# A change to a kernel

A Trainium2 kernel in raw Bass. Each change is traced through the code before it is run; then its result is given, and at the end why.

## The inputs

From the reference program:

~~~python
D_MODEL = 1024
BATCH = 1
SEQ = 256
DEPTH = 2
N_MIXERS = 3
D_FF = 2816
N_SUB = 3
EPS = 1e-6
A_HEADS = 8
A_DK = D_MODEL // A_HEADS
A_DV = D_MODEL // A_HEADS
A_CHUNK = 64
B_HEADS = 8
B_DH = D_MODEL // (2 * B_HEADS)
B_ROT = B_DH // 4
ROPE_THETA = 500000.0
Q_BLOCK = 128
C_WIDTH = 3
N_A = (DEPTH + 2) // N_MIXERS
N_B = (DEPTH + 1) // N_MIXERS
N_C = DEPTH // N_MIXERS
HEAD_DIM = 64
NSA_HEADS = 8
NSA_KV_GROUPS = 2
NSA_HPG = NSA_HEADS // NSA_KV_GROUPS
NSA_WIDTH = NSA_HEADS * HEAD_DIM
KV_WIDTH = NSA_KV_GROUPS * HEAD_DIM
CMP_BLOCK = 32
CMP_STRIDE = 16
CMP_HIDDEN = 128
SEL_BLOCK = 64
SEL_TOPK = 16
WINDOW = 512
GM_GROUPS = 8
GM_CHUNK = 128
GM_WIDTH = GM_GROUPS * HEAD_DIM
N_BRANCH = 2
ROPE_THETA_2 = 10000.0
NEG = -1e30
FORCE = 1e4
IN_SIZES = [NSA_WIDTH, 6 * KV_WIDTH, 3 * NSA_HEADS, 2 * GM_WIDTH, D_MODEL, D_MODEL]
IN_WIDTH = sum(IN_SIZES)
IN_SPLITS = np.cumsum(IN_SIZES)[:-1].tolist()
_drawn_inputs = setup_inputs
def setup_inputs(seed=0):
    out = dict(first_inputs(seed))
    for name, value in second_inputs(seed + 1).items():
        if name != "x":
            out[name + "_2"] = value
    return out
def setup_inputs(seed=0):
    import zlib
    import numpy as np
    out = dict(_drawn_inputs(seed))
    spreads = {}
    factors = {'a_onorm': 4.339,
     'b_qk_g': 5.111,
     'b_subln': 54.256,
     'cmp_pe_2': 52.242,
     'gm_ln_g_2': 61.268,
     'gm_ln_b_2': 69.567,
     'gm_bs_2': 46.308,
     'cmp_w1_2': 3.975,
     'cmp_w2_2': 3.597,
     'ffn_w_in_2': 3.253,
     'ffn_w_out_2': 3.278}
    for name, (base, spread) in spreads.items():
        noise = np.random.default_rng([zlib.crc32(name.encode()), seed]).standard_normal(out[name].shape)
        drawn = base * np.exp(spread * noise) if base else spread * noise
        out[name] = __import__('jax').numpy.asarray(drawn.astype(out[name].dtype))
    for name, factor in factors.items():
        out[name] = (out[name] * factor).astype(out[name].dtype)
    return out
~~~

## The kernel

This version passes the check below. Parts that the changes do not touch are left out, as marked.

~~~python
import math
from contextlib import ExitStack
import concourse.bass as bass
from concourse import mybir
F32 = mybir.dt.float32
F32R = mybir.dt.float32r
I32 = mybir.dt.int32
ACT = mybir.ActivationFunctionType
ALU = mybir.AluOpType
AX = mybir.AxisListType.X
P = 128
S = 256
NT = S // P
D = 1024
# ... lines 15 to 26 left out
NCMP = (S - 32) // 16 + 1
# ... lines 28 to 32 left out
C_ID = 0
# ... lines 34 to 61 left out
    def next(self, sem, by=1):
        name = label(sem)
        self.n[name] = self.n.get(name, 0) + by
        per = self.per.get(name, 0) if self.i is not None else 0
        return self.i * per + self.n[name] if per else self.n[name]
    def enter(self, i, per):
        self.i, self.per, self.before = i, {label(s): k for s, k in per}, dict(self.n)
# ... lines 69 to 78 left out
def build(nc, T, out, upto=99):
    with ExitStack() as ctx:
        def sb(name, shape, dt=F32):
            return ctx.enter_context(nc.sbuf_tensor(name, shape, dt))
        def sem(name):
            return ctx.enter_context(nc.semaphore(name))
        PY = ctx.enter_context(nc.psum_tensor("PY", [P, 4, 512], F32))
        GU = ctx.enter_context(nc.psum_tensor("GU", [P, 2, 512], F32))
        TM = ctx.enter_context(nc.psum_tensor("TM", [P, 2, 512], F32))
        PYt = PY[:, :, :].rearrange("p b (d s) -> p (b d) s", d=2)
# ... lines 89 to 93 left out
        xn = sb("xn", [P, NT, D])
        xH = sb("xH", [P, ND, S], F32R)
        xL = sb("xL", [P, ND, S], F32R)
        lastH = sb("lastH", [P, PIECE], F32R)
        lastL = sb("lastL", [P, PIECE], F32R)
        hH = sb("hH", [P, 2, S], F32R)
        hL = sb("hL", [P, 2, S], F32R)
# ... lines 101 to 103 left out
        M = sb("M", [P, ARENA])
# ... lines 105 to 136 left out
        PT = PY[:, :, :].rearrange("p (t b) (d s) -> p t (b d) s", t=NT, s=P)
        xH2 = xH[:, :, :].rearrange("p (b d) s -> p b (d s)", d=2)
        xL2 = xL[:, :, :].rearrange("p (b d) s -> p b (d s)", d=2)
        ident = cst[:, C_ID:C_ID + P]
# ... lines 141 to 151 left out
        qT = M[:, 2 * D:4 * D].rearrange("p (h s) -> p h s", s=S)
        kT = M[:, 4 * D:6 * D].rearrange("p (h s) -> p h s", s=S)
        vB = M[:, 6 * D:8 * D].rearrange("p (t n) -> p t n", t=NT)
        p_ = [M[:, n * D:(n + 1) * D].rearrange("p (m s) -> p m s", s=S) for n in (8, 9)]
        a_ = [M[:, (20 + n) * 512:(21 + n) * 512].rearrange("p (h s) -> p h s", s=S) for n in range(2)]
        aT = [M[:, (22 + n) * 512:(23 + n) * 512] for n in range(2)]
        rot = M[:, 24 * 512:25 * 512].rearrange("p (n t g d) -> p n t g d", n=4, t=NT, g=8)
        on_ = [M[:, n * D:(n + 1) * D] for n in range(NT)]
        v2_ = M[:, 0:512].rearrange("p (b t n) -> p b t n", b=2, t=NT)
        qT2 = M[:, 512:1536].rearrange("p (h s) -> p h s", s=S)
# ... lines 162 to 171 left out
        a2_ = [M[:, n:n + D].rearrange("p (m s) -> p m s", s=S) for n in (3072, 4096)]
# ... lines 173 to 178 left out
        cd_ = xn[:, 0, :].rearrange("p (t m c n) -> p t m c n", t=NT, m=4, c=2)
        qr_ = xn[:, 1, :].rearrange("p (t n) -> p t n", t=NT)
# ... lines 181 to 193 left out
        st8 = sb("st8", [P, 4, 32])
        GUf = GU[:, :, :].rearrange("p b n -> p (b n)")
        PAf = PY[:, 0:2, :].rearrange("p b n -> p (b n)")
        PBf = PY[:, 2:4, :].rearrange("p b n -> p (b n)")
        PAb, PBb = PY[:, 0:2, :], PY[:, 2:4, :]
# ... lines 199 to 241 left out
        s_readA = sem("s_readA")
# ... lines 243 to 249 left out
        s_o = sem("s_o")
        s_sq = sem("s_sq")
# ... lines 252 to 279 left out
        s_on = sem("s_on")
        s_ot = sem("s_ot")
# ... lines 282 to 293 left out
        def _(sp):
# ... lines 295 to 363 left out
            def ffn(l, j):
# ... lines 365 to 387 left out
                elif turns:
# ... lines 389 to 396 left out
            sp.dma_start(ident, T["table"][:, C_ID:C_ID + P]).then_inc(s_const, 16)
# ... lines 398 to 402 left out
            for l, j in PHASES:
                if j != 1:
                    ffn(l, j)
                elif l < 2:
# ... lines 407 to 421 left out
        def _(act):
            t = Tally(done=RING)
            def cut(words=PIECE, early=0):
                slot, to = t.next("piece") % RING, t.next("weights") % RING
                act.wait_ge(s_raw[slot], t.next(s_raw[slot], 32))
                act.wait_ge(s_eaten, t.next(s_eaten) - early)
                act.activation(wH[:, to, 0:words], raw[:, slot, 0:words], ACT.Copy).then_inc(s_high, 1)
# ... lines 429 to 435 left out
            def squares(i, first=False):
                if first and i == 0:
                    act.wait_ge(s_in, 16)
                for h in range(2):
# ... lines 440 to 443 left out
                    ins = act.activation(xn[:, i, half], x[:, i, half], ACT.Square, scale=1.0 / 32,
# ... lines 445 to 540 left out
            def head_norm(src, dst):
                act.wait_ge(s_o, t.next(s_o))
                act.activation(dst, src, ACT.Square).then_inc(s_sq, 1)
            def head_root(n):
                act.wait_ge(s_hvar, t.next(s_hvar))
                act.activation(st8[:, 1, 0:n], st8[:, 0, 0:n], ACT.Sqrt).then_inc(s_hsd, 1)
            def evacuate(dst, src, func=ACT.Copy):
                act.wait_ge(s_eaten, t.next("done", 2))
                act.activation(dst, src, func).then_inc(s_readA, 1)
# ... lines 550 to 552 left out
            def high_out(dst, src):
                act.wait_ge(s_ot, t.next(s_ot))
# ... lines 555 to 561 left out
            def query(grp):
                act.wait_ge(s_eaten, t.next("done", 2))
                act.activation(query_[grp], GUf, ACT.Silu).then_inc(s_sigq, 1)
            def hgrn():
# ... lines 566 to 582 left out
                head_norm(GUf, keys_[0])
                evacuate(g_[:, :, 0:512], PY[:, 0:2, :], ACT.Silu)
# ... lines 585 to 587 left out
                evacuate(v_[:, :, 512:D], PY[:, 0:2, :])
                cut()
                cut()
                high_out(xH[:, 0:4, :].rearrange("p d s -> p (d s)"), GUf)
                evacuate(g_[:, :, 512:D], PY[:, 0:2, :], ACT.Silu)
                cut()
                root_table()
                head_norm(GUf, keys_[1])
                head_root(8)
                cut()
                high_out(xH[:, 4:8, :].rearrange("p d s -> p (d s)"), TMf)
                t.next("done", 4)
            def high_group(grp):
                act.wait_ge(s_ot, t.next(s_ot))
                act.activation(xH[:, 4 * grp:4 * grp + 4, :].rearrange("p (b d) s -> p b (d s)", d=2),
                               TM[:, :, :] if grp else PAb, ACT.Identity, scale=subln).then_inc(s_xh, 1)
            def exponentials(u, width, into=None):
                act.wait_ge(s_max, t.next(s_max))
                for m in range(4):
                    ins = act.activation(p_[u % 2][:, m, 0:width], p_[u % 2][:, m, 0:width], ACT.Exp,
                                         bias=stu[:, u % 2, m:m + 1], accum_out=stu[:, u % 2, 4 + m:5 + m] if into is None else into[:, m:m + 1])
                ins.then_inc(s_exp, 1)
            def weights_out(u, width):
                act.wait_ge(s_at, t.next(s_at))
                act.activation(aT[u % 2][:, 0:width], TM[:, u % 2, 0:width], ACT.Copy).then_inc(s_aT, 1)
            def diff():
                norm(1, 1, "ffn")
                cut()
                act.wait_ge(s_trig, 1)
                act.activation(lam[:, 2:4], lam[:, 0:2], ACT.Exp)
                act.activation(ang[:, :, :, :].rearrange("p a t n -> p (a t n)"),
                               ang[:, :, :, :].rearrange("p a t n -> p (a t n)"), ACT.Sin).then_inc(s_trigd, 1)
                for c in range(4):
                    act.wait_ge(s_eaten, t.next("done", 2))
                    act.activation(sq_.rearrange("p (b n) -> p b n", b=2), PAb if c % 2 else GU[:, :, :],
                                   ACT.Square).then_inc(s_sq, 1)
                    head_root(16)
                    cut()
                    cut()
                    if c == 3:
                        exponentials(0, P, sums[:, 0:4])
                    act.wait_ge(s_ot, t.next(s_ot))
                    first = 4 * (c // 2)
                    dst = (kT if c % 2 else qT)[:, first:first + 4, :].rearrange("p h s -> p (h s)")
                    act.activation(dst, TMf, ACT.Copy).then_inc(s_aT, 1)
                evacuate(vB[:, :, 0:512], GU[:, :, :])
# ... lines 634 to 661 stand in the diff
            def nsa(l):
                norm(l, 1, "ffn")
                cut()
                cut(4 * 280)
                cut(4 * 280)
                act.wait_ge(s_ot, t.next(s_ot))
                src = TMf.rearrange("p (j g q n two) -> p j two n g q", j=2, g=2, q=16, two=2)
                for j in range(2):
                    for two in range(2):
                        r = slice(64 * two, 64 * two + 64)
                        ins = act.activation(cT_[r, j, :, 0:32].rearrange("p n (g q) -> p n g q", g=2),
                                             src[r, j, two], ACT.Copy)
                ins.then_inc(s_aT, 1)
                cut()
                cut()
                act.wait_ge(s_eaten, t.next("done", 6))
                act.activation(gates.rearrange("p t h c b -> p t (h c b)"), GU[:, :, 256:280],
                               ACT.Sigmoid).then_inc(s_gate, 1)
                turned(qT2.rearrange("p h s -> p (h s)"), TMf)
                act.wait_ge(s_cmp, t.next(s_cmp))
                t.next(s_cmp, 3)
                for k in range(2):
                    chained(act.activation(pec[:, k:k + 1], PY[:, 2, 64 * k + 32:64 * k + 33], ACT.Copy))
                hidden_ = lambda k: PY[:, 2, 64 * k:64 * k + 32].rearrange("p (g n) -> p g n", g=2)[:, :, 0:NCMP]
                act.activation(hc_[:, 0:2 * NCMP].rearrange("p (g n) -> p g n", g=2), hidden_(0), ACT.Silu,
                               bias=pec[:, 0:1])
                for c in range(2):
                    ins = act.activation(hcv_[:, :, c, :], hidden_(1), ACT.Silu, bias=pec[:, 1:2])
                ins.then_inc(s_hc, 1)
                cut()
                cut()
                evacuate(vg_, PY[:, 0:2, :], ACT.Gelu_apprx_tanh)
                act.wait_ge(s_bnv, t.next(s_bnv))
                act.activation(mv_[:, :, 1], mv_[:, :, 1], ACT.Sqrt).then_inc(s_bns, 1)
                turned(kT2.rearrange("p b g s -> p (b g s)"), TMf)
                cut()
                cut()
                evacuate(u_, GU[:, :, :], ACT.Gelu_apprx_tanh)
                cut()
                act.wait_ge(s_cx, t.next(s_cx))
                act.activation(pcf, pcf, ACT.Exp).then_inc(s_ce, 1)
                exponentials(0, P)
                cut()
                turned(xn[0:32 + NCMP, 0, :], TMf[0:32 + NCMP])
                turned(yT, GUf)
                gates_out = {0: sg_[0][:, :, 0:512], 2: sg_[0][:, :, 512:D], 4: sg_[1][:, :, 0:512],
                             6: sg_[1][:, :, 512:D]}
                for u in range(8):
# ... lines 710 to 716 left out
                    if u == 6:
                        act.wait_ge(s_eaten, t.next("done", 2))
                        act.activation(xH[:, 4:8, :].rearrange("p d s -> p (d s)"), yT, ACT.Copy).then_inc(s_xh, 1)
                        act.activation(gates_out[u], PY[:, 0:2, :], ACT.Sigmoid).then_inc(s_readA, 1)
                    elif u in gates_out:
                        evacuate(gates_out[u], PY[:, 0:2, :], ACT.Sigmoid)
                    if u < 7:
                        cut()
                act.wait_ge(s_o, t.next(s_o, 2))
                act.activation(xH[:, 0:4, :].rearrange("p d s -> p (d s)"), GUf, ACT.Copy).then_inc(s_xh, 1)
# ... lines 727 to 739 left out
            for l, j in PHASES:
# ... lines 741 to 746 left out
                elif l == 0:
                    hgrn()
                elif l == 1:
# ... lines 750 to 758 left out
        def _(dve):
# ... lines 760 to 763 left out
            def cut(words=PIECE):
                slot, to = t.next("piece") % RING, t.next("weights") % RING
                dve.wait_ge(s_high, t.next(s_high))
                dve.tensor_tensor(wL[:, to, 0:words], raw[:, slot, 0:words], wH[:, to, 0:words],
                                  ALU.subtract).then_inc(s_split, 1)
# ... lines 769 to 816 left out
            def output(i, h):
                half = slice(h * 512, (h + 1) * 512)
                chained(dve.tensor_tensor(xn[:, i, half], PY[:, 2 * i + h, :], gB[:, half], ALU.mult))
                dve.tensor_tensor(x[:, i, half], x[:, i, half], xn[:, i, half], ALU.add
# ... lines 821 to 837 left out
            def scaled_identity(i):
                dve.tensor_scalar(diag[:, i, :], ident, rstd[:, i:i + 1], None, ALU.mult).then_inc(s_xn, 1)
# ... lines 840 to 935 left out
            def head_rstd(groups, width, sq):
                dve.wait_ge(s_sq, t.next(s_sq))
                chained(dve.tensor_reduce(st8[:, 2, 0:groups], sq, AX, ALU.add))
                dve.tensor_scalar(st8[:, 0, 0:groups], st8[:, 2, 0:groups], 1.0 / width, EPS,
                                  ALU.mult, ALU.add).then_inc(s_hvar, 1)
                dve.wait_ge(s_hsd, t.next(s_hsd))
                chained(dve.reciprocal(st8[:, 3, 0:groups], st8[:, 1, 0:groups]))
                return st8[:, 3, 0:groups]
# ... lines 944 to 953 left out
            def sweep(grp, n):
# ... lines 955 to 957 left out
                shape = [P, 4 * S // (2 * m), m]
# ... lines 959 to 964 left out
            def select(grp, n):
                src = (TMf if (9 * grp + n) % 2 else PBf).rearrange("p (h s) -> p h s", s=P)
                if n == 0:
                    ins = dve.tensor_tensor(att, src, bc(ident.unsqueeze(1), [P, 8, P]), ALU.mult)
                elif n < 8:
# ... lines 970 to 984 left out
            def by_head(a):
                return a.rearrange("p (g n) -> p g n", n=P)
            def square_sums(grp):
                dve.wait_ge(s_sq, t.next(s_sq))
                chained(dve.tensor_reduce(st8[:, 2, 0:8], by_head(keys_[grp]), AX, ALU.add))
                dve.tensor_scalar(st8[:, 0, 0:8], st8[:, 2, 0:8], 1.0 / P, EPS, ALU.mult, ALU.add).then_inc(s_hvar, 1)
            def normed(grp):
                dve.wait_ge(s_hsd, t.next(s_hsd))
                chained(dve.reciprocal(st8[:, 3, 0:8], st8[:, 1, 0:8]))
                chained(dve.tensor_tensor(by_head(swept_[grp]), by_head(GUf), bc(st8[:, 3, 0:8].unsqueeze(2), [P, 8, P]),
                                          ALU.mult))
            def weighed(grp):
                o = by_head(swept_[grp])
                chained(dve.tensor_tensor(o, o, bc(vb[:, 0:P].unsqueeze(1), [P, 8, P]), ALU.mult))
                o = swept_[grp].rearrange("p (t n) -> p t n", t=NT)
                dve.tensor_tensor(o, o, g_[:, :, grp * 512:(grp + 1) * 512], ALU.mult).then_inc(s_on, 1)
            def hgrn():
# ... lines 1002 to 1026 left out
                dve.wait_ge(s_o, t.next(s_o))
# ... lines 1028 to 1042 left out
                low_out(xL[:, 0:4, :].rearrange("p d s -> p (d s)"), GUf, xH[:, 0:4, :].rearrange("p d s -> p (d s)"))
# ... lines 1044 to 1050 left out
                t.next(s_o)
                t.next(s_ot, 2)
                t.next(s_on, 2)
                t.next(s_readA, 4)
            def low_group(grp):
                dve.wait_ge(s_xh, t.next(s_xh))
                d = slice(4 * grp, 4 * grp + 4)
                dve.scalar_tensor_tensor(xL[:, d, :].rearrange("p (b d) s -> p b (d s)", d=2),
                                         TM[:, :, :] if grp else PAb, subln,
                                         xH[:, d, :].rearrange("p (b d) s -> p b (d s)", d=2),
                                         ALU.mult, ALU.subtract).then_inc(s_xl, 1)
# ... lines 1062 to 1088 left out
            def mask_and_max(u, tile, banks):
                dve.wait_ge(s_score, t.next(s_score))
                dst, width = p_[u % 2], P * (tile + 1)
                for m in range(4):
                    ins = dve.tensor_tensor_reduce(dst[:, m, 0:width], banks[:, m // 2, m % 2 * S:m % 2 * S + width],
# ... lines 1094 to 1106 left out
                for h in range(2):
                    ins = dve.scalar_tensor_tensor(a_[u % 2][:, h, 0:width], p_[u % 2][:, 2 + h, 0:width],
                                                   stt[:, 12 + h:13 + h], p_[u % 2][:, h, 0:width],
                                                   ALU.mult, ALU.add)
                ins.then_inc(s_a, 1)
            def rotate(x1, x2, cos, sin, y1, y2, tmp):
                dve.tensor_tensor(tmp[0], x1, cos, ALU.mult)
                dve.tensor_tensor(tmp[1], x2, sin, ALU.mult)
                dve.tensor_tensor(tmp[2], x2, cos, ALU.mult)
                chained(dve.tensor_tensor(tmp[3], x1, sin, ALU.mult))
                dve.tensor_tensor(y1, tmp[0], tmp[1], ALU.subtract)
                return dve.tensor_tensor(y2, tmp[2], tmp[3], ALU.add)
            def diff():
                cut()
                lambda_last()
                qk3 = qk_.rearrange("p (b g n) -> p b g n", b=2, n=64)
                q16 = qk_.rearrange("p (g n) -> p g n", n=64)
                q4 = qk_.rearrange("p (t g n) -> p t g n", t=NT, n=64)
                shape = [P, NT, 8, 8]
                for c in range(4):
                    banks = PAb if c % 2 else GU[:, :, :]
                    if c:
                        dve.wait_ge(s_ot, t.next(s_ot))
                    rstd_8 = head_rstd(16, 64, sq_.rearrange("p (g n) -> p g n", n=64))
                    chained(dve.tensor_tensor(qk3, banks.rearrange("p b (g n) -> p b g n", n=64),
                                              bc(rstd_8.rearrange("p (b g) -> p b g", b=2).unsqueeze(3),
                                                 [P, NT, 8, 64]), ALU.mult))
                    dve.sem_inc(s_readD, 1)
                    g = vb2[:, c % 2 * 64:(c % 2 + 1) * 64]
                    chained(dve.tensor_tensor(q16, q16, bc(g.unsqueeze(1), [P, 16, 64]), ALU.mult))
                    rotate(q4[:, :, :, 0:8], q4[:, :, :, 8:16], bc(ang[:, 1, :, :].unsqueeze(2), shape),
                           bc(ang[:, 0, :, :].unsqueeze(2), shape), q4[:, :, :, 0:8], q4[:, :, :, 8:16],
                           [rot[:, n] for n in range(4)]).then_inc(s_on, 1)
                    cut()
                    cut()
                t.next(s_ot)
                mask_and_max(0, 0, PBb)
                for u in range(8):
                    if u < 7:
                        if u:
                            dve.wait_ge(s_a, t.next(s_a))
                        mask_and_max(u + 1, (u + 1) % 2, PBb)
# ... lines 1149 to 1162 stand in the diff
                t.next(s_ot, 2)
                t.next(s_on, 6)
                t.next(s_readA)
            def keys_rotated(src, branch):
                x4 = src.rearrange("p t (g n) -> p t g n", g=2)
                shape, d = [P, NT, 2, 32], kd_[:, branch]
                tmp = [rt_[:, n * P:(n + 1) * P].rearrange("p (t g n) -> p t g n", t=NT, g=2) for n in range(4)]
                chained(rotate(x4[:, :, :, 0:32], x4[:, :, :, 32:64], bc(cos2.unsqueeze(2), shape),
                               bc(sin2.unsqueeze(2), shape), d[:, :, :, 0, 0:32], d[:, :, :, 0, 32:64], tmp))
                return dve.tensor_copy(d[:, :, :, 1, :], d[:, :, :, 0, :])
            def gated(u, tile):
                width, stt = P * (tile + 1), stu[:, u % 2, :]
                g, b = u // 2 % 2, u % 2
                dve.wait_ge(s_exp, t.next(s_exp))
                chained(dve.reciprocal(stt[:, 8:12], stt[:, 4:8]))
                gate = gates[:, tile, 2 * g:2 * g + 2, :, 1 + b].rearrange("p h c -> p c h")
                pairs = lambda a: a.rearrange("p (c h) -> p c h", c=2)
                chained(dve.tensor_tensor(pairs(stt[:, 12:16]), pairs(stt[:, 8:12]), gate, ALU.mult))
                if u > 1:
                    dve.wait_ge(s_at, t.next(s_at))
                for m in range(4):
                    ins = dve.tensor_scalar(a2_[u % 2][:, m, 0:width], p_[u % 2][:, m, 0:width],
                                            stt[:, 12 + m:13 + m], None, ALU.mult)
                ins.then_inc(s_a, 1)
            def nsa(l):
                cut()
                dve.wait_ge(s_eaten, t.next("done", 2))
                for i in range(NT):
                    dve.tensor_copy(cd_[:, i], bc(GU[:, i, 0:256].rearrange("p (m n) -> p m n", n=64).unsqueeze(2),
                                                  [P, 4, 2, 64]))
                dve.tensor_copy(cT_[:, :, :, 32:34].rearrange("p j n h -> p j h n"),
                                peT[:, (l - 2) * 32:(l - 1) * 32].rearrange("p (j h n) -> p j h n", j=2, h=2))
                dve.tensor_copy(v2_[:, 0], GU[:, :, 384:512])
                keys_rotated(GU[:, :, 256:384], 0).then_inc(s_on, 1)
                dve.wait_ge(s_on, t.next(s_on))
                dve.sem_inc(s_readD, 1)
                cut(4 * 280)
                cut(4 * 280)
                dve.wait_ge(s_eaten, t.next("done", 2))
                for i in range(NT):
                    x3 = PY[:, i, :].rearrange("p (h n) -> p h n", n=64)
                    y3 = qr_[:, i, :].rearrange("p (h n) -> p h n", n=64)
                    tmp = [rt_[:, n * S:(n + 1) * S].rearrange("p (h n) -> p h n", n=32) for n in range(4)]
# ... lines 1206 to 1209 left out
                ins.then_inc(s_on, 1)
                dve.wait_ge(s_on, t.next(s_on))
# ... lines 1212 to 1217 left out
                keys_rotated(GU[:, :, 0:128], 1).then_inc(s_on, 1)
                dve.wait_ge(s_on, t.next(s_on))
# ... lines 1220 to 1223 left out
                kv = PY[0:NCMP, 3, 0:256].rearrange("p (m n) -> p m n", n=64)
                for c in range(2):
                    r = slice(32 * c, 32 * c + NCMP)
                    dve.tensor_copy(vcb[r, :, c * 64:(c + 1) * 64],
                                    PY[r, 3, 128:256].rearrange("p (g n) -> p g n", n=64))
# ... lines 1229 to 1237 left out
                dve.wait_ge(s_readA, t.next(s_readA))
# ... lines 1239 to 1244 left out
                dve.tensor_copy(kcT[:, :, 0:NCMP], PY[:, 2, 0:32].rearrange("p (g n) -> p g n", g=2)[:, :, 0:NCMP]
# ... lines 1246 to 1265 left out
                spread = lambda k: bc(st8[:, k, 0:16].unsqueeze(2), [P, 16, NCMP])
                chained(dve.tensor_reduce(st8[:, 0, 0:16], pcf, AX, ALU.max))
                dve.tensor_tensor(pcf, pcf, spread(0), ALU.subtract).then_inc(s_cx, 1)
                mask_and_max(0, 0, PY[:, 2:4, :])
                dve.wait_ge(s_ce, t.next(s_ce))
                chained(dve.tensor_reduce(st8[:, 1, 0:16], pcf, AX, ALU.add))
                chained(dve.reciprocal(st8[:, 2, 0:16], st8[:, 1, 0:16]))
                chained(dve.tensor_tensor(st8[:, 3, 0:16], st8[:, 2, 0:16],
# ... lines 1274 to 1280 left out
                dve.wait_ge(s_sv, t.next(s_sv))
                y4, u4 = (a.rearrange("p t (g n) -> p t g n", n=64) for a in (y_, u_))
                p4 = GUf.rearrange("p (g t n) -> p t g n", t=NT, n=64)
                at = 2 * ND + 12 * ND + (l - 2) * 8
                chained(dve.tensor_tensor(y4, p4, bc(cols[:, at:at + 8].unsqueeze(1).unsqueeze(3), [P, NT, 8, 64]),
                                          ALU.add))
                dve.tensor_tensor(y4, y4, u4, ALU.mult).then_inc(s_yb, 1)
                for u in range(8):
                    gated(u, u // 4)
                    if u < 7:
                        mask_and_max(u + 1, (u + 1) // 4, PY[:, 2:4, :])
                        cut()
                t.next(s_at, 2)
                low_out(xL[:, 4:8, :].rearrange("p d s -> p (d s)"), yT, xH[:, 4:8, :].rearrange("p d s -> p (d s)"))
                cut()
                def second(h):
                    for i in range(NT):
                        chained(dve.tensor_tensor(y_[:, i, :], PY[:, 2 * i + 1 - h, :],
                                                  sg_[1][:, i, h * 512:(h + 1) * 512], ALU.mult))
                def merged(h):
                    cols_h = slice(h * 512, (h + 1) * 512)
                    chained(dve.tensor_tensor(xn[:, :, cols_h], (TM if h else GU)[:, :, :], sg_[0][:, :, cols_h],
                                              ALU.mult))
                    dve.tensor_tensor(xn[:, :, cols_h], xn[:, :, cols_h], y_, ALU.add).then_inc(s_merged, 1)
                def low_half(h, src):
                    d = slice(4 * h, 4 * h + 4)
                    low_out(xL[:, d, :].rearrange("p d s -> p (d s)"), src, xH[:, d, :].rearrange("p d s -> p (d s)"))
                dve.wait_ge(s_eaten, t.next("done", 13))
                second(1)
                low_half(0, GUf)
                cut()
                cut()
                dve.wait_ge(s_eaten, t.next("done", 2))
                merged(1)
                dve.wait_ge(s_merged, t.next(s_merged))
                second(0)
                low_half(1, TMf)
                cut()
                dve.wait_ge(s_eaten, t.next("done", 1))
                merged(0)
                cut()
                low_half(0, TMf)
# ... lines 1323 to 1329 stand in the diff
                chained(dve.reciprocal(inv.rearrange("p (t q n) -> p t q n", t=NT, q=2), given))
                chained(dve.tensor_tensor(inv2, inv, inv, ALU.mult))
                dve.wait_ge(s_sq, t.next(s_sq))
# ... lines 1333 to 1338 stand in the diff
                chained(dve.tensor_tensor(factor, factor, inv, ALU.mult))
                if grp == 0:
                    dve.wait_ge(s_readA, t.next(s_readA, 3))
                dve.tensor_tensor(by_head(on_[grp]), by_head(GUf if grp else on_[0]),
                                  bc(factor.unsqueeze(2), [P, 8, P]), ALU.mult).then_inc(s_on, 1)
            chained(dve.memset(hcv[:, :, :], 0.0))
            chained(dve.memset(vcb[:, :, :], 0.0))
            chained(dve.memset(pcs[:, :], 0.0))
            dve.memset(ones[:, :], 1.0).then_inc(s_ones, 1)
            dve.sem_inc(s_split, RING)
            dve.sem_inc(s_adafree, ADA_RING)
            t.next(s_adafree, ADA_RING)
            dve.wait_ge(s_cs, 1)
            dve.wait_ge(s_const, N_CONST * 16)
            for c in range(ADA_FIRST):
                start_products(0)
                start_products(1)
                ada_store(c, s_startfree, 2 * c + 2)
                if c > 1:
                    root(c - 2)
                    scaled_identity(c - 2)
            before, pieces = None, 0
            for l, j in PHASES:
                if before is None:
                    cut()
                if before != "ffn":
                    cut()
                boundary(l, j, before, pieces)
                if j != 1:
                    ffn(l, j)
                elif l == 0:
                    hgrn()
                elif l == 1:
                    diff()
                else:
                    nsa(l)
                before = "mixer" if j == 1 else "ffn"
                pieces = 3 * NF if j != 1 else PIECES[l] - (22 if l > 1 else 0)
            outputs_0(before)
            if len(PHASES) == 12:
                dve.wait_ge(s_late, 16 * (N_LATE + 1))
                fg = ln_.rearrange("p a n -> p (a n)")
# ... lines 1381 to 1388 left out
        def _(pe):
# ... lines 1390 to 1426 left out
            def turn_hidden():
                for i in range(NT):
                    for f in range(2):
                        ins = pe.transpose(TM[:, 0, f * S + i * P:f * S + (i + 1) * P],
                                           sh[:, 1, i, f * P:(f + 1) * P], ident)
                ins.then_inc(s_ht, 1)
            def down_tile(i, slot, first):
                for f in range(2):
                    a = slice(i * P, (i + 1) * P)
                    halves = [slice(f * D + h * 512, f * D + (h + 1) * 512) for h in range(2)]
                    ins = times_three([PY[:, 2 * i + h, :] for h in range(2)], hH[:, f, a], hL[:, f, a],
# ... lines 1438 to 1446 left out
            def down_last(i):
                a = slice(i * P, (i + 1) * P)
                for h in range(2):
                    for f in range(2):
                        b = slice(f * D + h * 512, f * D + (h + 1) * 512)
                        ins = times_three([PY[:, 2 * i + h, :]], hHt[:, f, :] if i else hH[:, f, a],
# ... lines 1453 to 1455 left out
            def turn_tile(i):
                for f in range(2):
                    ins = pe.transpose(TM[:, 0, f * S + i * P:f * S + (i + 1) * P], sh[:, 1, i, f * P:(f + 1) * P], ident)
                ins.then_inc(s_ht, 1)
            def ffn(l, j):
# ... lines 1461 to 1485 left out
                pe.transpose(TM[0:rows, 1, 0:P], gcol[:, 0:rows], ident).then_inc(s_gt, 1)
# ... lines 1487 to 1520 left out
            def channel_part(banks, q, slot, ks):
                for k in ks:
                    d = 4 * q + k
                    for n in range(4):
                        w = slice(k * 512 + n * P, k * 512 + (n + 1) * P)
                        o = banks[:, n * S:(n + 1) * S]
# ... lines 1527 to 1536 left out
            def project(q, h, tiles=(0, ND - 1)):
                by_token([PY[:, 2 * i + h, :] for i in range(NT)], q, 512, tiles)
            def project_last(q, tiles=(0, ND - 1)):
                slots = [t.next("piece") % RING for _ in range(2)]
                for i in range(NT):
                    for h in range(2):
                        if i == 0:
                            pe.wait_ge(s_split, t.next(s_split))
                        token_tile(PY[:, 2 * i + h, :], q, slots[h], i, 512, tiles).then_inc(s_eaten if i else s_y, 1)
# ... lines 1546 to 1561 left out
            def attend(grp):
# ... lines 1563 to 1568 left out
                ins.then_inc(s_o, 1)
            def turn_heads(grp, dst):
                pe.wait_ge(s_on, t.next(s_on))
                for h in range(4):
                    for i in range(NT):
                        ins = pe.transpose(dst[:, h * S + i * P:h * S + (i + 1) * P],
                                           swept_[grp][:, i * 512 + h * P:i * 512 + (h + 1) * P], ident)
                ins.then_inc(s_ot, 1)
            def hgrn():
                norm_and_first()
                B = [PY[:, i, :] for i in range(NT)]
# ... lines 1580 to 1585 left out
                pe.wait_ge(s_readA, t.next(s_readA))
                by_channel(GUf, 0)
                by_channel(GUf, 1)
# ... lines 1589 to 1598 left out
                channel_part(GUf, 0, slot, (0, 1))
                gram(0, 3)
                channel_part(GUf, 0, slot, (2, 3)).then_inc(s_eaten, 1)
                gram(0, 4)
                slot = open_piece()
                channel_part(GUf, 1, slot, (0, 1))
                gram(0, 5)
                channel_part(GUf, 1, slot, (2, 3)).then_inc(s_eaten, 1)
# ... lines 1607 to 1620 left out
                pe.wait_ge(s_readA, t.next(s_readA))
# ... lines 1622 to 1631 left out
                pe.wait_ge(s_readA, t.next(s_readA))
# ... lines 1633 to 1637 left out
                turn_heads(0, GUf)
# ... lines 1639 to 1644 left out
                pe.wait_ge(s_readA, t.next(s_readA))
# ... lines 1646 to 1650 left out
            def scores(u, tile, keys, heads, queries, banks):
                if u:
                    pe.wait_ge(s_scored, t.next(s_scored))
                for n, h in enumerate(heads):
                    for c in range(2):
                        r = slice(c * 64, (c + 1) * 64)
                        ins = pe.matmul(banks[:, c, n * S:n * S + P * (tile + 1)], queries[r, h, tile * P:(tile + 1) * P],
                                        keys(h)[r, 0:P * (tile + 1)], start=True, stop=True)
                ins.then_inc(s_score, 1)
            def turn_weights(u, tile, maps):
                pe.wait_ge(s_a, t.next(s_a))
                for h in range(2):
                    for k in range(tile + 1):
                        n = h * (tile + 1) + k
                        ins = pe.transpose(TM[:, u % 2, n * P:(n + 1) * P], a_[u % 2][:, h, k * P:(k + 1) * P], ident)
                ins.then_inc(s_at, 1)
            def diff():
                norm_and_first()
                A, B = [GU[:, i, :] for i in range(NT)], [PY[:, i, :] for i in range(NT)]
                keys = lambda h: kT[:, h, :]
                heads = lambda u: (u // 2 * 2, u // 2 * 2 + 1)
                following = lambda u: scores(u, u % 2, keys, heads(u), qT, PBb)
                for c in range(1, 5):
                    if c > 1:
                        pe.wait_ge(s_readD, t.next(s_readD))
                    for q in range(2):
                        if c == 4 and q == 1:
                            following(0)
                        by_token(B if c % 2 else A, q)
                    turn_chunk(c - 1)
                slots = [t.next("piece") % RING for _ in range(2)]
                def value_half(part, q, i):
                    cols_v = slice(part * S, (part + 1) * S)
                    for k in range(4):
                        d = 4 * q + k
                        a, b = slice(i * P, (i + 1) * P), slice(k * 512 + part * S, k * 512 + (part + 1) * S)
                        ins = times_three([B[i][:, cols_v]], xH[:, d, a], xL[:, d, a], [wH[:, slots[q], b]],
                                          [wL[:, slots[q], b]], d == 0, d == ND - 1)
                    return ins
                for u in range(8):
                    tile, first = u % 2, 4 * (u // 4)
                    if u == 0:
                        following(1)
                        pe.wait_ge(s_aT, t.next(s_aT))
                    turn_weights(u, tile, 2)
                    if u < 6:
                        following(u + 2)
                    if u == 0:
                        pe.wait_ge(s_readD, t.next(s_readD))
                    if u < 4:
                        if u % 2 == 0:
                            pe.wait_ge(s_split, t.next(s_split))
                        ins = value_half(0, u // 2, u % 2)
                        if u == 3:
                            ins.then_inc(s_half, 1)
                    elif u < 6:
                        if u == 4:
# ... lines 1708 to 1726 stand in the diff
                        for k in range(tile + 1):
                            m = n * (tile + 1) + k
                            ins = pe.matmul(GU[:, tile, (h - first) * P:(h - first + 1) * P],
                                            aT[u % 2][:, m * P:(m + 1) * P],
# ... lines 1731 to 1736 stand in the diff
                    for i in range(NT):
                        ins = pe.transpose(TMf[:, h * S + i * P:h * S + (i + 1) * P],
                                           on_[1][:, i * 512 + h * P:i * 512 + (h + 1) * P], ident)
                ins.then_inc(s_ot, 1)
                pe.wait_ge(s_xl, t.next(s_xl))
                project_last(1)
            def turn_chunk(c):
                if c > 3:
                    return
                pe.wait_ge(s_on, t.next(s_on))
                if c:
                    pe.wait_ge(s_aT, t.next(s_aT))
                for h in range(4):
                    for i in range(NT):
                        ins = pe.transpose(TMf[:, h * S + i * P:h * S + (i + 1) * P],
                                           qk_[:, i * 512 + h * P:i * 512 + (h + 1) * P], ident)
                ins.then_inc(s_ot, 1)
            def turn_tiles(dst, src):
                for d in range(4):
                    for i in range(NT):
                        ins = pe.transpose(dst[:, d * S + i * P:d * S + (i + 1) * P], src(i, d), ident)
                ins.then_inc(s_ot, 1)
            def nsa(l):
                norm_and_first()
                A, B = [GU[:, i, :] for i in range(NT)], [PY[:, i, :] for i in range(NT)]
                def chunk(banks, width=512):
                    for q in range(2):
                        by_token([b[:, 0:width] for b in banks], q, width)
                chunk(B)
                pe.wait_ge(s_on, t.next(s_on))
                turn_tiles(TMf, lambda i, m: cd_[:, i, m].rearrange("p c n -> p (c n)"))
                pe.wait_ge(s_readD, t.next(s_readD))
                chunk(A, width=280)
                pe.wait_ge(s_on, t.next(s_on))
                pe.wait_ge(s_aT, t.next(s_aT))
                turn_tiles(TMf, lambda i, h: qr_[:, i, h * P:(h + 1) * P])
                pe.wait_ge(s_w1, 48 * (l - 1))
                for j in range(2):
                    for n in range(16):
                        w = w1_[j][:, n * P:(n + 1) * P]
                        ins = pe.matmul(PY[:, 2, 64 * j:64 * j + 33], w, cT_[:, j, n % 8, n // 8:n // 8 + 33],
                                        start=(n == 0), stop=(n == 15))
# ... lines 1779 to 1782 left out
                for j in range(2):
                    for g in range(2):
# ... lines 1785 to 1787 left out
                        ins = pe.matmul(PY[0:rows, 3, m * 64:(m + 1) * 64], given, w2_[:, j, :], start=True, stop=True)
                ins.then_inc(s_cmp, 1)
                pe.wait_ge(s_on, t.next(s_on))
# ... lines 1791 to 1795 left out
                for g in range(2):
                    ins = pe.transpose(PY[:, 2, g * 16:g * 16 + NCMP],
                                       kcd[0:NCMP, g].rearrange("p c n -> p (c n)"), ident[0:NCMP, 0:NCMP])
# ... lines 1799 to 1812 left out
                following = lambda u: scores(u, u // 4, keys(u), pairs(u), qT2, PY[:, 2:4, :])
                following(0)
                pe.wait_ge(s_readA, t.next(s_readA))
# ... lines 1816 to 1818 left out
                pe.wait_ge(s_readA, t.next(s_readA))
# ... lines 1820 to 1824 left out
                for h in range(4):
                    for i in range(NT):
                        at = (4 * i + h) * 64
                        ins = pe.transpose(TMf[0:32 + NCMP, h * S + i * P:h * S + (i + 1) * P],
                                           pcs[:, at:at + 32 + NCMP], ident)
                ins.then_inc(s_ot, 1)
# ... lines 1831 to 1834 left out
                turn_tiles(GUf, lambda i, d: y_[:, i, d * P:(d + 1) * P])
                def compressed_out():
                    pe.wait_ge(s_aT, t.next(s_aT))
                    for g in range(2):
                        pe.matmul(GU[:, g, :], vcb[0:32 + NCMP, g, :], xn[0:32 + NCMP, 0, g * 512:(g + 1) * 512],
                                  start=True, stop=False, skip_group_check=True)
                for u in range(8):
# ... lines 1842 to 1847 left out
                    for m in range(4):
                        for k in range(tile + 1):
                            dst = TMf[:, (2 * m + k) * P:(2 * m + k + 1) * P] if tile else \
                                TM[:, u % 2, m * P:(m + 1) * P]
                            ins = pe.transpose(dst, a2_[u % 2][:, m, k * P:(k + 1) * P], ident)
# ... lines 1853 to 1856 left out
                    elif u < 7:
                        if u % 2:
                            pe.wait_ge(s_readA, t.next(s_readA))
                        by_token(B, (u + 1) % 2)
                    else:
                        pe.wait_ge(s_scored, t.next(s_scored))
                        pe.wait_ge(s_readA, t.next(s_readA))
                        pe.wait_ge(s_xl, t.next(s_xl))
                        by_token([PY[:, 0, :], PY[:, 2, :]], 1, tiles=(4, 7))
# ... lines 1866 to 1873 left out
                    if u % 4 == 3:
                        ins.then_inc(s_o, 1)
                by_token([PY[:, 1, :], PY[:, 3, :]], 1, tiles=(4, 7))
# ... lines 1877 to 1882 left out
                turn_tiles(TMf, lambda i, d: xn[:, i, (4 + d) * P:(5 + d) * P])
# ... lines 1884 to 1887 left out
                turn_tiles(TMf, lambda i, d: xn[:, i, d * P:(d + 1) * P])
# ... lines 1889 to 1893 left out
            for l, j in PHASES:
                if j != 1:
                    ffn(l, j)
                elif l == 0:
                    hgrn()
                elif l == 1:
# ... lines 1900 to 1902 left out
def table():
# ... lines 1904 to 1914 left out
    token = np.arange(S)
# ... lines 1916 to 1918 left out
    inv = np.float32(1.0) / (10000.0 ** (np.arange(0, 64, 2) / 64)).astype(np.float32)
    for at, f in ((C_COS, np.cos), (C_SIN, np.sin)):
        v = f((token.astype(np.float32)[:, None] * inv[None, :]).astype(np.float64))
        a[:, at:at + NT * 32] = v.reshape(NT, P, 32).transpose(1, 0, 2).reshape(P, -1)
    for at, f in ((C_CCOS, np.cos), (C_CSIN, np.sin)):
        a[0:NCMP, at:at + 32] = f((ends.astype(np.float32)[:, None] * inv[None, :]).astype(np.float64))
# ... lines 1925 to 1928 left out
def kernel(**inputs):
# ... lines 1930 to 1965 left out
    out = nc.dram_tensor("out", (1, S, D), F32, kind="ExternalOutput").ap()
# ... lines 1967 to 1969 left out
~~~

## The check

Each version is built for the chip and then run in the instruction-level simulator with its race detector on. The run must end, and the outputs must be finite and agree with the reference within bounds. A version can fail by a data race, a semaphore race, a deadlock, NaN or inf, wrong values, a read of memory that it has not written, or a refusal by the build. The simulator fills memory that was never written with NaN and refuses most reads of bytes that still belong to an earlier tile.

## Change 1, to the kernel above

~~~diff
--- before.py
+++ after.py
@@ -634,28 +634,32 @@
                 cut()
                 for u in range(8):
                     if u == 4:
-                        head_norm(GUf, xn[:, 0, :])
+                        act.wait_ge(s_o, t.next(s_o))
                         act.activation(on_[0], GUf, ACT.Copy).then_inc(s_readA, 1)
                     if u < 7:
                         exponentials(u + 1, P * ((u + 1) % 2 + 1), sums[:, 4 * u + 4:4 * u + 8])
+                    if u == 7:
+                        high_group(0)
                     weights_out(u, S * (u % 2 + 1))
                     if u == 3:
                         act.wait_ge(s_half, 1)
                         act.activation(vB[:, :, 512:768], PAb[:, :, 0:256], ACT.Copy).then_inc(s_readA, 1)
                     if u == 4:
+                        act.wait_ge(s_readA, t.next(s_readA, 3))
+                        act.activation(xn[:, 0, :], on_[0], ACT.Square).then_inc(s_sq, 1)
+                    if u == 5:
                         head_root(8)
-                    if u == 5:
                         evacuate(vB[:, :, 768:D], PAb[:, :, 256:512])
-                        cut()
                     if u == 6:
-                        high_group(0)
                         cut()
                 root_table()
                 head_norm(GUf, xn[:, 0, :])
                 head_root(8)
                 cut()
+                cut()
                 high_group(1)
                 t.next("done", 4)
+                t.next(s_readA)
             def turned(dst, src):
                 act.wait_ge(s_ot, t.next(s_ot))
                 act.activation(dst, src, ACT.Copy).then_inc(s_aT, 1)
@@ -1149,14 +1153,15 @@
                     difference(u, u % 2)
                     if u == 0:
                         cut()
-                    if u == 4:
+                    if u == 5:
+                        out_variance(0)
+                    if u == 6:
                         out_norm(0)
-                    if u == 5:
-                        cut()
-                    if u == 6:
-                        low_group(0)
-                        cut()
+                low_group(0)
+                cut()
+                out_variance(1)
                 out_norm(1)
+                cut()
                 cut()
                 low_group(1)
                 t.next(s_at, 2)
@@ -1323,7 +1328,7 @@
                 cut()
                 t.next(s_merged)
                 t.next(s_readA, 5)
-            def out_norm(grp):
+            def out_variance(grp):
                 by_head = lambda a: a.rearrange("p (g n) -> p g n", n=P)
                 inv, inv2 = st8[:, 3, 8:16], st8[:, 2, 8:16]
                 given = sums[:, 16 * grp:16 * grp + 16].rearrange("p (q t m) -> p t q m", q=2, t=NT)[:, :, :, 0:2]
@@ -1333,6 +1338,9 @@
                 chained(dve.tensor_reduce(st8[:, 2, 0:8], by_head(xn[:, 0, :]), AX, ALU.add))
                 chained(dve.tensor_tensor(st8[:, 2, 0:8], st8[:, 2, 0:8], inv2, ALU.mult))
                 dve.tensor_scalar(st8[:, 0, 0:8], st8[:, 2, 0:8], 1.0 / P, EPS, ALU.mult, ALU.add).then_inc(s_hvar, 1)
+            def out_norm(grp):
+                by_head = lambda a: a.rearrange("p (g n) -> p g n", n=P)
+                inv = st8[:, 3, 8:16]
                 dve.wait_ge(s_hsd, t.next(s_hsd))
                 factor = st8[:, 3, 0:8]
                 chained(dve.reciprocal(factor, st8[:, 1, 0:8]))
@@ -1708,19 +1716,11 @@
                             pe.wait_ge(s_readA, t.next(s_readA))
                         value_half(1, u - 4, 0)
                         value_half(1, u - 4, 1).then_inc(s_eaten, 1)
-                    elif u == 6:
-                        pe.wait_ge(s_readA, t.next(s_readA))
-                        pe.wait_ge(s_on, t.next(s_on))
-                        for h in range(4):
-                            for i in range(NT):
-                                ins = pe.transpose(PY[:, h // 2, h % 2 * S + i * P:h % 2 * S + (i + 1) * P],
-                                                   on_[0][:, i * 512 + h * P:i * 512 + (h + 1) * P], ident)
-                        ins.then_inc(s_ot, 1)
-                    else:
+                    elif u == 7:
                         pe.wait_ge(s_scored, t.next(s_scored))
                         pe.wait_ge(s_xl, t.next(s_xl))
                         project(0, 0)
-                    if u in (0, 4):
+                    if u in (0, 4, 6):
                         pe.wait_ge(s_readA, t.next(s_readA))
                     pe.wait_ge(s_aT, t.next(s_aT))
                     for n, h in enumerate(heads(u)):
@@ -1731,6 +1731,13 @@
                                             vB[:, k, h * P:(h + 1) * P], start=(k == 0), stop=(k == tile))
                     if u % 4 == 3:
                         ins.then_inc(s_o, 1)
+                    if u == 6:
+                        pe.wait_ge(s_on, t.next(s_on))
+                        for h in range(4):
+                            for i in range(NT):
+                                ins = pe.transpose(PY[:, h // 2, h % 2 * S + i * P:h % 2 * S + (i + 1) * P],
+                                                   on_[0][:, i * 512 + h * P:i * 512 + (h + 1) * P], ident)
+                        ins.then_inc(s_ot, 1)
                 project(0, 1)
                 pe.wait_ge(s_on, t.next(s_on))
                 for h in range(4):
~~~

### Trace

1. Hunks in order.
 - ACT `diff()`: at `u == 4`, `head_norm(GUf, xn[:, 0, :])` becomes a bare `s_o` wait. The Square now reads `on_[0]` after `act.wait_ge(s_readA, t.next(s_readA, 3))`. `head_root(8)` moves behind it, to `u == 5`. `high_group(0)` moves from u=6 to u=7. One `cut()` moves to the tail, and `t.next(s_readA)` is added.
 - DVE `diff()`: `out_variance(0)` at u=5, `out_norm(0)` at u=6, `low_group(0)` after the loop, cuts moved later.
 - DVE `out_norm` is split in two, touching `st8`, `sums`, `s_sq`, `s_hvar`, `s_hsd`.
 - PE `diff()`: the turn of `on_[0]` into PY banks 0 and 1 moves behind the u=6 value products. The `s_readA` wait moves into `if u in (0, 4, 6)`.

2. Cut counts. ACT before: u=5, u=6, tail, so 3. After: u=6 and two in the tail, so 3. DVE before: u=5, u=6, tail, so 3. After: one behind `low_group(0)` and two behind `out_norm(1)`, so 3. The piece numbering holds.

3. Can the later cuts starve PE? `value_half` at u=0 and u=2 uses the 11th and 12th pieces (five chunks of two come before), and DVE cuts nothing between u=0 and the tail. So at least 12 pieces are split by then. `project(0, 0)` needs the 13th: ACT cuts it just ahead of the u loop, DVE at u=0. `project(0, 1)` needs the 14th, which ACT cuts at u=6 and DVE behind `low_group(0)`; only the 15th and 16th, for `project_last(1)`, are cut by DVE behind `out_norm(1)`. That needs `s_sq` from the tail `head_norm`, which needs `s_o` from the u=7 products, and these precede `project(0, 1)` on PE. The 15th needs a freed slot, and 13 or 14 pieces are eaten by then without any later wait. No cycle.

4. PE waits on `s_readA`, relative to the start of `diff`. ACT increments: `evacuate(vB[:, :, 0:512])` gives 1, the u=3 copy 2, the u=4 copy to `on_[0]` 3, the u=5 evacuate 4. PE waits 1 at u=0, 2 and then 3 at u=4, and 4 at u=6. The products of u=6 read heads 6 and 7, which is `vB` columns 768:1024, written by increment 4. The u=6 transposes into banks 0 and 1 also stand behind 4, the last read of `PAb[:, :, 256:512]`. Both are covered.

5. Wait cycle around u=4 to u=7.
 - ACT u=4: `s_o` comes from PE u=3, `s_at` from `turn_weights(4)`, then Square and `s_sq`.
 - DVE u=5: `mask_and_max(6)`, `difference(5)`, `out_variance(0)` waits `s_sq` and raises `s_hvar`. ACT u=5 takes it after `weights_out(5)`, raises `s_hsd`, then evacuates behind PE's u=5 `s_eaten`.
 - DVE u=6: `mask_and_max(7)`, `difference(6)`, `out_norm(0)` raises `s_on`. PE waits for it after the u=6 products, which need only `aT` 6.
 - ACT u=7: `high_group(0)` waits `s_ot` from that turn, then `weights_out(7)` waits for `turn_weights(7)`, which PE issues before waiting `s_xl`. DVE reaches `low_group(0)` after `difference(7)`, whose `s_exp` came at ACT u=6.
 Everything proceeds.

6. Does the split of `out_norm` lose a value? `inv` is `st8[:, 3, 8:16]`, written by a chained reciprocal in `out_variance(0)`. The printed parts of `mask_and_max` and `difference` touch `p_`, `a_`, `stt` and the score banks, not `st8`. `factor` is `st8[:, 3, 0:8]`, disjoint from it. `out_variance(1)` overwrites `inv` after its chained read in `out_norm(0)`. The tail Square overwrites `xn[:, 0, :]` after ACT has taken `s_hvar`, raised after the first reduction. Sound.

7. Does DVE's in-place write of `on_[0]` collide with ACT's new read? DVE writes after `s_hsd`, which follows `s_hvar`, which follows `s_sq`, raised by the Square itself. Ordered.

8. Are banks 0 and 1 safe between ACT, DVE and PE? `high_group(0)` reads behind `s_ot`, `low_group(0)` behind `s_xh`, and `project(0, 0)` writes banks 0 and 2 behind `s_xl` and `s_scored`. `xH[:, 0:4]` was last read by `value_half`, earlier on PE than the turn that raises `s_ot`. Closed.

9. The new read on ACT. The write is `act.activation(on_[0], GUf, ACT.Copy).then_inc(s_readA, 1)`. Next come the four Exp instructions of `exponentials(5)` and the copy of `weights_out(4)`. The read is `act.activation(xn[:, 0, :], on_[0], ACT.Square)`. The Trainium skill's VectorE page says the pipeline drain does not make a same-engine read-after-write safe, and reports the stale case for a ScalarE accumulator output too. It also says that one intervening DVE op removed it in measurement. That is not a semaphore order, and the code's own `chained(...)` on ACT in `nsa` shows that such pairs are given one. So the wait on `s_readA` must carry the order.

10. What number does the wait use? `Tally.next` returns the engine's own running count. `s_readA` is not cleared in the printed code and has already been raised in `hgrn`, which runs as l=0 before `diff` at l=1. There PE waits it four times and DVE books `t.next(s_readA, 4)`. ACT's printed `hgrn` ends with `t.next("done", 4)` and books no `s_readA`, though some of its lines are left out. ACT's `evacuate` increments without counting. ACT's old `diff` booked none of its 4 increments either, so any later ACT wait on this semaphore would have been off; the old ACT evidently did not use it as a wait.

11. With an ACT count of 0 at entry, `t.next(s_readA, 3)` is 3. The semaphore stands at 4 after `hgrn`, then 5 and 6, and the copy to `on_[0]` raises it to 7. The needed threshold is 4 + 3 = 7, which is what DVE computes for its wait of 3. A wait for 3 passes at once. The omitted lines of ACT's `hgrn` could hold a booking of 4; that would repair the number.

12. Does another wait cover the copy by accident? `s_max` 5 comes from DVE work that needs scores and `s_a`, not the copy. `s_at` 4 comes from `turn_weights(4)`, which PE issues before its u=4 wait for the third `s_readA` increment. The first PE instruction behind the copy is the u=4 product, whose results do not return to ACT before the Square. So nothing orders the read behind the copy if the threshold is 3.

13. Weighing. Waits, cuts, banks and `st8` close. The remaining fault is the ACT wait for 3 on a semaphore already at 6, which leaves write and read of `on_[0]` on ScalarE without an order; the race detector would report that before any value is compared. It hinges on ACT having no `s_readA` booking in omitted `hgrn` lines, which the old `diff` makes likely. The forecast is a data race, with a pass as the alternative if the booking exists.

Verdict before the run: it fails with a data race (chance of passing: 36 in 100).

### Result

The version failed with a data race.

~~~text
RaceCondition: Single-core race (core 0)
READ(M) without proper synchronization with prior op WRITE(M) which is Activation instruction #383, but this READ is only synchronized with Activation instructions through #381.
Prior Instruction I-1889 : ACT Activation wait:S[s_o]>=3 out=[dt.float32@M_set:[[13312, 128], [1, 1024]]] in=[dt.float32@GU_set:[[1024, 128], [1, 1024]], 0, 1, 0] func=ActivationFunctionType.Copy  update:S[s_readA]++1
Current Instruction I-1898 : ACT Activation wait:S[s_readA]>=3 out=[dt.float32@xn_set:[[2048, 128], [1, 1024]]] in=[dt.float32@M_set:[[13312, 128], [1, 1024]], 0, 1, 0] func=ActivationFunctionType.Square  update:S[s_sq]++1
~~~

## Trying a fix

Steps 10 and 11 found it: I-1898's `s_readA`>=3 is the ACT tally without `hgrn`'s four increments, so I-1889's increment, the seventh, stays uncounted. ACT must book four as DVE does; the tail of its `hgrn` is where those increments belong.

~~~diff
--- before.py
+++ after.py
@@ -598,4 +598,5 @@
                 high_out(xH[:, 4:8, :].rearrange("p d s -> p (d s)"), TMf)
                 t.next("done", 4)
+                t.next(s_readA, 4)
             def high_group(grp):
                 act.wait_ge(s_ot, t.next(s_ot))
~~~

The Square's wait becomes 4 + 3 = 7, which only the copy into `on_[0]` reaches, and DVE already waits for the same number before its write there. ACT raised the count itself earlier in its queue, so no deadlock follows. No other printed ACT wait uses `s_readA`. The remaining risk is a fault in the moved turns, cuts or `st8` uses that the race hid; recounting their waits shows none. Chance of passing: 87 in 100.

The patched version passed the check.

The run confirms that the booking in `hgrn` makes the Square wait for the copy, and that no fault showed behind the race in the simulator; the patched version was not run on a chip. The patch cures the fault: the new threshold is a real order, not a quieter check. It keeps every moved line of change 1. Booking the four at the entry of ACT's `diff` would serve as well. Only three of the four increments in ACT's `hgrn` are printed; the count of four rests on PE's four waits, DVE's booking of four and a left-out line.

## Why change 1 failed

The rule is the checker's, as the message applies it: a read on ScalarE needs a wait or an explicit drain covering the earlier ScalarE write of the same bytes. Before the change the Square read `GUf`, so the printed lines of ACT's `diff` did not read `on_[0]` back. Harm on a chip is unclear: four Exp instructions and the `weights_out` copy lie between, while the stale reads on the Trainium skill's VectorE page are of adjacent instructions.

The trace in hindsight. The cause was reached in steps 9 to 12; step 11 decided it and its count holds. Step 11 left open whether ACT's left-out `hgrn` lines book the four; the message's threshold shows that they do not, and the pass of the patched version fits four increments there. Step 3's "12 pieces are split by then" rests on left-out lines; the passing run shows that the moved cuts do not deadlock. Step 5 is wrong that the u=6 products "need only `aT` 6": by `if u in (0, 4, 6)` they also wait for the fourth `s_readA` increment, as step 4 counted; ACT raises it at u=5, so no cycle follows. The closed points on banks, `st8` and in-place writes are also borne out by that run, in the simulator only.

To carry over. When a change gives an engine its first counted wait on a semaphore that earlier phases already raised, add up every earlier increment and compare the sum with what that engine's own tally has booked.
